# A change to a kernel

A Trainium2 kernel in Tile. Each change is traced through the code before it is run; then its result is given, and at the end why.

## The inputs

From the reference program:

~~~python
D_MODEL = 1024
BATCH = 1
SEQ = 256
DEPTH = 2
DEC_BATCH = 8
DEC_SEQ = 8
PAST_LEN = 2048
PAGE_SIZE = 128
N_META = 16
GLA_HEADS = 4
GLA_DK = D_MODEL // 2 // GLA_HEADS
GLA_DV = D_MODEL // GLA_HEADS
GLA_KEY = GLA_HEADS * GLA_DK
GLA_VAL = GLA_HEADS * GLA_DV
GATE_RANK = 16
GATE_TAU = 16.0
CHUNK = 64
CONV_CH = D_MODEL
CONV_WIDTH = 31
D_FF = 2816
EPS = 1e-6
SPLITS = (GLA_KEY, GLA_KEY, GLA_VAL, GLA_VAL, GATE_RANK, 2 * CONV_CH, D_MODEL, D_MODEL)
D_IN = GLA_KEY * 2 + GLA_VAL * 2 + GATE_RANK + 2 * CONV_CH + 2 * D_MODEL
kernel_name = "gla_conformer_conv_macaron_decode_step"
_first_inputs = setup_inputs
_narrow_inputs = setup_inputs
~~~

The reference program's inputs, by name, type and shape:

~~~text
x_prompt: float32 [1, 256, 1024]
x_sample: float32 [8, 8, 1024]
state_gla: float32 [2, 8, 4, 128, 256]
cache_conv: float32 [2, 8, 30, 1024]
meta_tokens: float32 [16, 1024]
norm_ffn1: float32 [2, 1024]
w_ffn1_gate: float32 [2, 1024, 2816]
w_ffn1_up: float32 [2, 1024, 2816]
w_ffn1_down: float32 [2, 2816, 1024]
norm_mix: float32 [2, 1024]
w_in: float32 [2, 1024, 7184]
w_decay_up: float32 [2, 16, 512]
b_decay: float32 [2, 512]
gla_norm: float32 [2, 1024]
w_dw: float32 [2, 31, 1024]
b_dw: float32 [2, 1024]
conv_norm: float32 [2, 1024]
w_pw: float32 [2, 1024, 1024]
w_out: float32 [2, 1024, 1024]
norm_ffn2: float32 [2, 1024]
w_ffn2_gate: float32 [2, 1024, 2816]
w_ffn2_up: float32 [2, 1024, 2816]
w_ffn2_down: float32 [2, 2816, 1024]
norm_final: float32 [1024]
~~~

## The kernel

This version passes the check below.

~~~python
from contextlib import ExitStack
import numpy as np
import concourse.bass as bass
import concourse.tile as tile
from concourse import mybir
from concourse._compat import with_exitstack
F32 = mybir.dt.float32
F32R = mybir.dt.float32r
U32 = mybir.dt.uint32
AF = mybir.ActivationFunctionType
ALU = mybir.AluOpType
D = 1024
KB = D // 128
DEPTH = 2
META = 16
SEQ = 256
NS = 8
LS = 8
NSAMP = NS * LS
T = SEQ + NSAMP + META
TY = SEQ + NSAMP
TP = 384
PROMPT = META + SEQ
FF = 2816
FB = FF // 128
HEADS = 4
DK = 128
DV = 256
RANK = 16
TAPS = 31
HIST = TAPS - 1
EPS = 1e-6
TAU = 16.0
UP = HIST + PROMPT
US = HIST + LS
UW = UP + NS * US
CHUNK = 128
HALF = CHUNK // 2
NCH = SEQ // CHUNK
O_Q, O_K, O_V, O_G, O_LR = 0, 512, 1024, 2048, 3072
O_A = O_LR + RANK
O_GA = O_A + D
O_MA = O_GA + D
O_MB = O_MA + D
V_F1, V_MIX, V_GLA, V_CN, V_F2, V_BDW = 0, 16, 32, 48, 64, 80
V_FIN = 96
V_DW = 104
NV = V_DW + DEPTH * KB * TAPS
C_ID = 0
C_SEQ = 128
C_CUM = C_SEQ + NS
TAIL = NSAMP + META
N_CUM = 2 * CHUNK + 2 * TAIL
NC_CONST = C_CUM + N_CUM
V_WIDTH = (352, 344, 344)
V_OFF = (0, 336, 680)
def weight_plan():
    plan = []
    for l in range(DEPTH):
        plan += [("gu", l, 1, i) for i in range(2 * FB)]
        plan += [("dn", l, 1, i) for i in range(4 * KB)]
        plan += [("glu", l, 0, i) for i in range(6)]
        plan += [("v", l, O_V, i) for i in range(12)]
        plan += [("glu", l, 0, i) for i in range(6, 2 * KB)]
        plan += [("in", l, O_Q, i) for i in range(4)]
        plan += [("in", l, O_K, i) for i in range(4)]
        plan += [("in", l, O_G, i) for i in range(8)]
        plan += [("in", l, O_MA, i) for i in range(8)]
        plan += [("in", l, O_MB, i) for i in range(8)]
        plan += [("pw", l, 0, i) for i in range(8)]
        plan += [("out", l, 0, i) for i in range(8)]
        plan += [("gu", l, 2, i) for i in range(2 * FB)]
        plan += [("dn", l, 2, i) for i in range(4 * KB)]
    return plan
DN_CUT = (0, 6, 11, 17, 22)
def piece_shape(kind, i):
    if kind == "dn":
        return DN_CUT[i % 4 + 1] - DN_CUT[i % 4], 128
    if kind == "v":
        return KB // 4, V_WIDTH[i // 4]
    return KB, 128
class Clocked:
    def __init__(self, eng, add):
        self.eng = eng
        self.add = add
    def __getattr__(self, name):
        fn = getattr(self.eng, name)
        def call(*args, **kw):
            out = kw["out"] if "out" in kw else args[0]
            n = 1
            for x in out.shape[1:]:
                n *= x
            self.add(n * {"reciprocal": 6.25}.get(name, 1.04) + 110.0)
            return fn(*args, **kw)
        return call
@with_exitstack
def trunk_kernel(ctx, tc, wts, x_in, vecs, consts, masks, wdecay, cache, state,
                 y_out, sp_out, ss_out, u_out):
    nc = tc.nc
    PE, ACT, POOL, SP = nc.tensor, nc.scalar, nc.gpsimd, nc.sync
    clock = {"pe": 0.0, "dve": 0.0}
    def dve_time(t):
        clock["dve"] += t
    DVE = Clocked(nc.vector, dve_time)
    def mm(out, a, b, start, stop):
        n = 1
        for x in b.shape[1:]:
            n *= x
        clock["pe"] += (n / 2.4 + 2.5) * (4 if b.dtype == F32 else 1)
        PE.matmul(out, a, b, start=start, stop=stop)
    cst = ctx.enter_context(tc.tile_pool(name="cst", bufs=1))
    wpool = ctx.enter_context(tc.tile_pool(name="wts", bufs=2))
    tmp = ctx.enter_context(tc.tile_pool(name="tmp", bufs=2))
    psum = ctx.enter_context(tc.tile_pool(name="psum", bufs=4, space=bass.MemoryType.PSUM))
    h = cst.tile([128, KB, T], F32, name="h")
    xh = cst.tile([128, KB, TP], F32R, name="xh")
    xl = cst.tile([128, KB, TP], F32R, name="xl")
    u = cst.tile([128, KB, UW], F32, name="u")
    vec = cst.tile([128, NV], F32, name="vec")
    con = cst.tile([128, NC_CONST], F32, name="con")
    msk = cst.tile([128, 3 * 128], U32, name="msk")
    ones_d = cst.tile([128, 128], F32, name="ones_d")
    ones_v = cst.tile([128, 128], F32, name="ones_v")
    eps = cst.tile([128, 1], F32, name="eps")
    one = cst.tile([128, 1], F32, name="one")
    scratch = cst.tile([128, 1], F32, name="scratch")
    probs = [cst.tile([128, 3, 128], F32, name=f"probs{i}") for i in range(2)]
    ident = con[:, C_ID:C_ID + 128]
    seqm = con[:, C_SEQ:C_SEQ + NS]
    def vcol(base, l, b, n=KB):
        return vec[:, base + l * n + b:base + l * n + b + 1]
    def bank(name, tag="mm", bufs=4):
        return psum.tile([128, 512], F32, tag=tag, name=name, bufs=bufs)
    def row(name, bufs=2, dt=F32):
        return tmp.tile([128, T], dt, tag=name, name=name, bufs=bufs)
    def grp(g):
        return slice(g * 128, (g + 1) * 128)
    class Weights:
        RAW = 4
        SPLIT = 5
        LEAD = 3
        def __init__(self):
            self.plan = weight_plan()
            self.raw = {}
            self.hl = {}
            self.loaded = 0
            self.split_to = 0
            self.at = -1
            self.off = [0]
            for kind, _, _, i in self.plan:
                nk, nw = piece_shape(kind, i)
                self.off.append(self.off[-1] + 128 * nk * nw)
        def load(self, upto):
            while self.loaded <= min(upto, len(self.plan) - 1):
                i = self.loaded
                nk, nw = piece_shape(self.plan[i][0], self.plan[i][3])
                t = wpool.tile([128, 1024], F32, tag="raw", name=f"raw{i}", bufs=self.RAW)
                SP.dma_start(t[:, :nk * nw], wts[self.off[i]:self.off[i + 1]].rearrange("(p c) -> p c", p=128))
                self.raw[i] = t
                self.loaded += 1
        def split(self, upto):
            while self.split_to <= min(upto, len(self.plan) - 1):
                i = self.split_to
                kind = self.plan[i][0]
                nk, nw = piece_shape(kind, self.plan[i][3])
                self.load(i)
                raw = self.raw.pop(i)[:, :nk * nw]
                wh = wpool.tile([128, 1024], F32R, tag="wh", name=f"wh{i}", bufs=self.SPLIT)
                wl = wpool.tile([128, 1024], F32R, tag="wl", name=f"wl{i}", bufs=self.SPLIT)
                ACT.copy(wh[:, :nk * nw], raw)
                eng = DVE if kind in ("gu", "dn", "out") else POOL
                eng.tensor_tensor(out=wl[:, :nk * nw], in0=raw, in1=wh[:, :nk * nw].bitcast(F32), op=ALU.subtract)
                self.hl[i] = [t[:, :nk * nw].rearrange("p (k c) -> p k c", k=nk) for t in (wh, wl)]
                self.split_to += 1
        def use(self, kind):
            self.at += 1
            i = self.at
            assert self.plan[i][0] == kind, (self.plan[i], kind)
            self.split(i + self.LEAD)
            self.load(self.split_to + self.RAW - 1)
            return self.hl.pop(i)
    W = Weights()
    tasks = []
    filler = [None]
    def fill():
        if filler[0] is not None and clock["dve"] + 7000.0 < clock["pe"]:
            if next(filler[0], 0) == 0:
                filler[0] = None
    def tick():
        task = tasks.pop(0) if tasks else None
        if task is not None:
            task()
        fill()
    def mm3(out, w, a, k, start, stop, n, wk=None):
        wk = k if wk is None else wk
        wh, wl = w[0][:, wk], w[1][:, wk]
        ah, al = a[0][:, k, 0:n], a[1][:, k, 0:n]
        mm(out[:, 0:n], wh, ah, start, False)
        mm(out[:, 0:n], wh, al, False, False)
        mm(out[:, 0:n], wl, ah, False, stop)
    X = (xh, xl)
    def proj(out, w, a, n=T):
        for k in range(KB):
            mm3(out, w, a, k, k == 0, k == KB - 1, n)
            tick()
    def proj_pair(o0, o1, w0, w1, a, n=T, ready=KB - 1):
        for o, w in ((o0, w0), (o1, w1)):
            for k in range(ready):
                mm3(o, w, a, k, k == 0, False, n)
        for k in range(ready, KB):
            for o, w in ((o0, w0), (o1, w1)):
                mm3(o, w, a, k, False, k == KB - 1, n)
    class Norm:
        def __init__(self):
            self.sum = None
            self.last = None
        def add(self, src, n=T, eng=POOL):
            if self.sum is None:
                self.sum = tmp.tile([128, TP], F32, tag="ssum", name="ssum", bufs=2)
                POOL.memset(self.sum[:, n:TP], 0.0)
                ACT.activation(self.sum[:, 0:n], src, AF.Square)
            else:
                sq = row("sq", bufs=2)
                ACT.activation(sq[:, 0:n], src, AF.Square)
                eng.tensor_tensor(out=self.sum[:, 0:n], in0=self.sum[:, 0:n], in1=sq[:, 0:n], op=ALU.add)
        def rstd(self, ones, n=T):
            return self.inverse(self.mean_sqrt(ones, n), n)
        def add_last(self, src, n=T):
            self.last = row("sq", bufs=2)
            ACT.activation(self.last[:, 0:n], src, AF.Square)
        def mean_sqrt(self, ones, n=T):
            ps = bank("nrm", "aux", 2)
            mm(ps[:, 0:n], ones, self.sum[:, 0:n], True, self.last is None)
            if self.last is not None:
                mm(ps[:, 0:n], ones, self.last[:, 0:n], False, True)
            sd = row("sd", bufs=1)
            ACT.activation(sd[:, 0:n], ps[:, 0:n], AF.Sqrt, bias=eps)
            return sd
        def inverse(self, sd, n=T):
            r = row("rstd", bufs=2)
            DVE.reciprocal(r[:, 0:n], sd[:, 0:n])
            return r
    def emit_x(b, gcol, norm, n=T, add=True):
        src = h[:, b, 0:n]
        ACT.activation(xh[:, b, 0:n], src, AF.Identity, scale=gcol)
        DVE.scalar_tensor_tensor(out=xl[:, b, 0:n], in0=src, scalar=gcol, in1=xh[:, b, 0:n].bitcast(F32),
                                 op0=ALU.mult, op1=ALU.subtract)
        if add:
            norm.add(src, n)
    def ffn(norm, next_block, n=T, ready=KB - 1, aside=None):
        rstd = None
        with tc.tile_pool(name="ffn", bufs=1, reuse_waits="tile") as fp:
            ah = fp.tile([128, FB, T], F32R, name="act_hi")
            al = fp.tile([128, FB, T], F32R, name="act_lo")
            for j in range(FB):
                pg = bank("pg", *(("mm", 4), ("cv", 1))[j % 3 == 2])
                pu = bank("pu", *(("mm", 4), ("cs", 1))[j % 3 == 2])
                w0 = W.use("gu")
                if j == 8 and aside is not None:
                    aside()
                if j == 0:
                    w1 = W.use("gu")
                    proj_pair(pg, pu, w0, w1, X, n, ready)
                    rstd = norm.rstd(ones_d, n)
                else:
                    proj(pg, w0, X, n)
                DVE.tensor_tensor(out=pg[:, 0:n], in0=pg[:, 0:n], in1=rstd[:, 0:n], op=ALU.mult)
                s = row("gate", bufs=2)
                ACT.activation(s[:, 0:n], pg[:, 0:n], AF.Silu)
                if j:
                    w1 = W.use("gu")
                    proj(pu, w1, X, n)
                DVE.tensor_tensor(out=pu[:, 0:n], in0=pu[:, 0:n], in1=rstd[:, 0:n], op=ALU.mult)
                DVE.tensor_tensor(out=pu[:, 0:n], in0=pu[:, 0:n], in1=s[:, 0:n], op=ALU.mult)
                ACT.copy(ah[:, j, 0:n], pu[:, 0:n])
                DVE.tensor_tensor(out=al[:, j, 0:n], in0=pu[:, 0:n], in1=ah[:, j, 0:n].bitcast(F32),
                                  op=ALU.subtract)
            ACT.activation(scratch, eps, AF.Sqrt)
            for m in range(KB):
                pd = bank("pd")
                for q in range(4):
                    w = W.use("dn")
                    for k in range(DN_CUT[q], DN_CUT[q + 1]):
                        mm3(pd, w, (ah, al), k, k == 0, k == FB - 1, n, k - DN_CUT[q])
                DVE.scalar_tensor_tensor(out=h[:, m, 0:n], in0=pd[:, 0:n], scalar=0.5, in1=h[:, m, 0:n],
                                         op0=ALU.mult, op1=ALU.add)
                next_block(m)
    def u_sample(b):
        return u[:, b, UP:UW].rearrange("p (s w) -> p s w", s=NS)
    def mixer(l, norm, next_block):
        last = l == DEPTH - 1
        n = TY if last else T
        skip = META if last else 0
        clock["pe"] = clock["dve"] = 0.0
        mx, gl, kx = ExitStack(), ExitStack(), ExitStack()
        mp = mx.enter_context(tc.tile_pool(name="mix", bufs=1, reuse_waits="tile"))
        gp = gl.enter_context(tc.tile_pool(name="gla", bufs=1, reuse_waits="tile"))
        kp = kx.enter_context(tc.tile_pool(name="key", bufs=1, reuse_waits="tile"))
        lah = mp.tile([128, 3, 512], F32R, tag="wg", name="lah")
        lal = mp.tile([128, 3, 512], F32R, tag="sb", name="lal")
        qt = gp.tile([128, HEADS, T], F32, name="qt")
        kt = gp.tile([128, HEADS, TP], F32, name="kt")
        kuT = gp.tile([128, 4, HEADS * DK], F32, name="kuT")
        v = gp.tile([128, 3, HEADS * DV], F32, name="v")
        dec = gp.tile([128, HEADS, 2 * NCH + NS], F32, name="dec")
        rT = gp.tile([128, 3], F32, name="rT")
        alr = kp.tile([128, TP], F32R, name="alr")
        wds = kp.tile([128, 512], F32R, name="wds")
        wdec = kp.tile([128, 512], F32, tag="la", name="wdec", bufs=3)
        wdr = kp.tile([128, 512], F32R, tag="la", name="wdr", bufs=3)
        lr = kp.tile([128, 3, RANK], F32, name="lr")
        la = {}
        cum = kp.tile([128, N_CUM], F32R, name="cum")
        lrs = kp.tile([128, 3, 128], F32, name="lrs")
        ku = kp.tile([128, HEADS, TP], F32, name="ku")
        ACT.dma_start(wdec, wdecay[l])
        for t in (kt, ku):
            POOL.memset(t[:, :, T:TP], 0.0)
        POOL.memset(lrs, 0.0)
        for c in (RANK, 64 + RANK):
            POOL.memset(lrs[:, :, c:c + 1], 1.0)
        ACT.copy(cum, con[:, C_CUM:])
        ACT.copy(wds[0:64], wdec[0:64])
        ACT.copy(wdr[64:128], wdec[64:128])
        POOL.tensor_tensor(out=wds[64:128], in0=wdec[64:128], in1=wdr[64:128].bitcast(F32), op=ALU.subtract)
        POOL.memset(kuT[0:64, 3], 0.0)
        cnorm = Norm()
        ready = [0]
        def conv_gen():
            for b in range(KB):
                while b >= ready[0]:
                    yield 1
                acc = bank("acc", "cv", 1)
                acs = bank("acs", "cs", 1)
                us = u_sample(b)
                accs = acs[:, 0:NSAMP].rearrange("p (s w) -> p s w", s=NS)
                for i in range(TAPS):
                    wcol = vec[:, V_DW + (l * KB + b) * TAPS + i:V_DW + (l * KB + b) * TAPS + i + 1]
                    for o, src in ((acc[:, skip:PROMPT], u[:, b, skip + i:PROMPT + i]), (accs, us[:, :, i:i + LS])):
                        if i == 0:
                            DVE.tensor_scalar(out=o, in0=src, scalar1=wcol, scalar2=vcol(V_BDW, l, b),
                                              op0=ALU.mult, op1=ALU.add)
                        else:
                            DVE.scalar_tensor_tensor(out=o, in0=src, scalar=wcol, in1=o, op0=ALU.mult, op1=ALU.add)
                    if i == TAPS - 1:
                        ACT.copy(u[:, b, 0:SEQ], acc[:, META:PROMPT])
                        ACT.copy(u[:, b, SEQ:TY], acs[:, 0:NSAMP])
                        if not last:
                            ACT.copy(u[:, b, TY:T], acc[:, 0:META])
                        cnorm.add(u[:, b, 0:n], n)
                    yield 1
        conv = conv_gen()
        def decay_lr():
            for c in (0, 64):
                ACT.copy(lrs[:, :, c:c + RANK].bitcast(F32R), lr)
            POOL.tensor_tensor(out=lrs[:, :, 32:32 + RANK], in0=lr, in1=lrs[:, :, 0:RANK], op=ALU.subtract)
        def decay_alr():
            pt = bank("plr", "aux", 2)
            for g in range(3):
                PE.transpose(pt[:, grp(g)], lrs[:, g], ident)
                clock["pe"] += 108.0
            ACT.copy(alr, pt[:, :TP])
        pz = {}
        def decay_z(g):
            pz[g] = bank("pz", *(("aux", 2) if g < 2 else ("mm", 4)))
            mm(pz[g], alr[:, grp(g)], wds, True, True)
            la[g] = kp.tile([128, 512], F32, tag="la", name="la", bufs=3)
            ACT.activation(la[g], pz[g], AF.Abs)
        def decay_exp():
            for g in range(3):
                ACT.activation(la[g], la[g], AF.Exp, scale=-1.0)
        def decay_ln():
            for g in range(3):
                ACT.activation(la[g], la[g], AF.Ln, bias=one)
        def decay_min(g):
            DVE.scalar_tensor_tensor(out=la[g], in0=pz[g], scalar=0.0, in1=la[g], op0=ALU.min, op1=ALU.subtract)
        def decay_split(g):
            ACT.copy(lah[:, g], la[g])
            POOL.tensor_tensor(out=lal[:, g], in0=la[g], in1=lah[:, g].bitcast(F32), op=ALU.subtract)
        def cumulate(out, hd, g):
            hs = slice(hd * DK, (hd + 1) * DK)
            m = cum[:, 0:2 * CHUNK] if g < NCH else cum[:, 2 * CHUNK:N_CUM]
            mm(out, lah[:, g, hs], m, True, False)
            mm(out, lal[:, g, hs], m, False, True)
        def decay_prompt(hd):
            pb = bank("pb", "aux", 2)
            for g in range(NCH):
                cumulate(pb[:, 2 * g * CHUNK:2 * (g + 1) * CHUNK], hd, g)
            v4 = pb.rearrange("p (g x c) -> p g x c", g=NCH, x=2)
            for dst, x, sign in ((qt, 0, 1.0), (kt, 0, -1.0), (ku, 1, 1.0)):
                ACT.activation(dst[:, hd, 0:SEQ].rearrange("p (g c) -> p g c", g=NCH), v4[:, :, x], AF.Exp,
                               scale=sign / TAU)
            ACT.activation(dec[:, hd, 0:2 * NCH], pb[:, CHUNK - 1::CHUNK], AF.Exp, scale=1.0 / TAU)
        def decay_tail(h0):
            pb = bank("pbt", "aux", 2)
            for e in range(2):
                cumulate(pb[:, 2 * e * TAIL:2 * (e + 1) * TAIL], h0 + e, NCH)
            v4 = pb[:, 0:4 * TAIL].rearrange("p (h x c) -> p h x c", h=2, x=2)
            hh = slice(h0, h0 + 2)
            for dst, x, sign in ((qt, 0, 1.0), (kt, 0, -1.0), (ku, 1, 1.0)):
                ACT.activation(dst[:, hh, SEQ:T], v4[:, :, x], AF.Exp, scale=sign / TAU)
            ACT.activation(dec[:, hh, 2 * NCH:], v4[:, :, 0, LS - 1:NSAMP:LS], AF.Exp, scale=1.0 / TAU)
        def decay_end():
            POOL.memset(ku[:, :, CHUNK - 1:SEQ:CHUNK], 1.0)
        def v_proj(i):
            nw = V_WIDTH[i]
            pv = [bank("pv") for _ in range(3)]
            for c in range(4):
                wh, wl = W.use("v")
                for g in range(3):
                    for k in range(2):
                        kk = 2 * c + k
                        mm(pv[g][:, :nw], xh[:, kk, grp(g)], wh[:, k], kk == 0, False)
                        mm(pv[g][:, :nw], xl[:, kk, grp(g)], wh[:, k], False, False)
                        mm(pv[g][:, :nw], xh[:, kk, grp(g)], wl[:, k], False, kk == KB - 1)
                        tick()
            nv = nw - (RANK if i == 0 else 0)
            if i == 0:
                for g in range(3):
                    ACT.activation(lr[:, g], pv[g][:, nv:nw], AF.Identity, scale=rT[:, g:g + 1])
            for g in range(3):
                ACT.activation(v[:, g, V_OFF[i]:V_OFF[i] + nv], pv[g][:, :nv], AF.Identity, scale=rT[:, g:g + 1])
        shared = {}
        def glu_block(j):
            pa, pg = bank("pa"), bank("pga")
            w0 = W.use("glu")
            if j == 0:
                w1 = W.use("glu")
                proj_pair(pg, pa, w0, w1, X)
                shared["rstd"] = norm.rstd(ones_d)
                pt = bank("rT", "aux", 2)
                for g in range(3):
                    mm(pt[:, g:g + 1], norm.sum[:, grp(g)], ones_d[:, 0:1], True, True)
                sT = tmp.tile([128, 3], F32, tag="sT", name="sT", bufs=1)
                ACT.activation(sT, pt[:, 0:3], AF.Sqrt, bias=eps)
                DVE.reciprocal(rT, sT)
            else:
                proj(pg, w0, X)
            DVE.tensor_tensor(out=pg[:, :T], in0=pg[:, :T], in1=shared["rstd"], op=ALU.mult)
            s = row("gate", bufs=2)
            ACT.activation(s, pg[:, :T], AF.Sigmoid)
            if j:
                w1 = W.use("glu")
                proj(pa, w1, X)
            DVE.tensor_tensor(out=pa[:, :T], in0=pa[:, :T], in1=shared["rstd"], op=ALU.mult)
            DVE.tensor_tensor(out=u[:, j, HIST:HIST + META], in0=pa[:, TY:T], in1=s[:, TY:T], op=ALU.mult)
            DVE.tensor_tensor(out=u[:, j, HIST + META:UP], in0=pa[:, :SEQ], in1=s[:, :SEQ], op=ALU.mult)
            DVE.tensor_tensor(
                out=u_sample(j)[:, :, HIST:US],
                in0=pa[:, SEQ:TY].rearrange("p (s w) -> p s w", s=NS),
                in1=s[:, SEQ:TY].rearrange("p (s w) -> p s w", s=NS), op=ALU.mult)
            SP.dma_start(u_out[l, j], u[:, j])
            ready[0] = j + 1
            if j == 0:
                filler[0] = conv
        for j in range(3):
            glu_block(j)
        rstd = shared["rstd"]
        v_proj(0)
        at = {0: decay_lr, 6: decay_alr, 14: decay_exp, 18: decay_ln, 70: decay_end}
        for g in range(3):
            at.update({10 + g: lambda g=g: decay_z(g), 24 + g: lambda g=g: decay_min(g),
                       32 + 2 * g: lambda g=g: decay_split(g)})
        for hd in range(HEADS):
            at[48 + 3 * hd] = lambda hd=hd: decay_prompt(hd)
        at.update({60: lambda: decay_tail(0), 64: lambda: decay_tail(2)})
        tasks.extend([at.get(k) for k in range(71)])
        v_proj(1)
        v_proj(2)
        for j in range(3, KB):
            glu_block(j)
        assert not tasks
        for hd in range(HEADS):
            pq = bank("pq")
            proj(pq, W.use("in"), X, n)
            DVE.scalar_tensor_tensor(out=pq[:, 0:n], in0=pq[:, 0:n], scalar=DK ** -0.5, in1=rstd[:, 0:n],
                                     op0=ALU.mult, op1=ALU.mult)
            DVE.tensor_tensor(out=qt[:, hd, 0:n], in0=pq[:, 0:n], in1=qt[:, hd, 0:n], op=ALU.mult)
        def transposes(hd):
            pt = bank("ptr", "aux", 2)
            for g in range(3):
                PE.transpose(pt[:, grp(g)], ku[:, hd, grp(g)], ident)
                clock["pe"] += 108.0
            hs = slice(hd * DK, (hd + 1) * DK)
            ACT.copy(kuT[:, 0:3, hs], pt[:, :384].rearrange("p (g d) -> p g d", g=3))
            ACT.copy(kuT[64:128, 3, hs], pt[64:128, grp(2)])
        for hd in range(HEADS):
            pk = bank("pk")
            proj(pk, W.use("in"), X)
            DVE.tensor_tensor(out=pk[:, :T], in0=pk[:, :T], in1=rstd, op=ALU.mult)
            DVE.tensor_tensor(out=kt[:, hd, :T], in0=pk[:, :T], in1=kt[:, hd, :T], op=ALU.mult)
            DVE.tensor_tensor(out=ku[:, hd, :T], in0=pk[:, :T], in1=ku[:, hd, :T], op=ALU.mult)
            tasks.extend([None] * (7 if hd else 17) + [lambda hd=hd: transposes(hd)])
        def gate_block(b, fn, dst):
            pg = bank("pgate")
            proj(pg, W.use("in"), X, n)
            DVE.tensor_tensor(out=pg[:, 0:n], in0=pg[:, 0:n], in1=rstd[:, 0:n], op=ALU.mult)
            if dst is not None:
                ACT.activation(dst[:, b, 0:n], pg[:, 0:n], fn)
            else:
                s = row("gate", bufs=2)
                ACT.activation(s[:, 0:n], pg[:, 0:n], fn)
                POOL.tensor_tensor(out=wg[:, b, 0:n], in0=wg[:, b, 0:n], in1=s[:, 0:n], op=ALU.mult)
        wg = mp.tile([128, KB, T], F32, tag="wg", name="wg")
        sb = mp.tile([128, KB, T], F32, tag="sb", name="sb")
        gate_block(0, AF.Silu, wg)
        gate_block(1, AF.Silu, wg)
        gate_block(2, AF.Silu, wg)
        while tasks:
            tick()
        kx.close()
        hp = gl.enter_context(tc.tile_pool(name="heads", bufs=1, reuse_waits="tile"))
        s0 = {}
        def load_s0(i):
            if i < 2 * HEADS:
                t = hp.tile([128, NS // 2, DV], F32, tag="s0", name="s0", bufs=3)
                SP.dma_start(t, state[l, i // 2, i % 2])
                s0[i] = t
        for i in range(3):
            load_s0(i)
        def scores(hd, st):
            ps = bank("sc")
            for g in range(3):
                e = min((g + 1) * 128, n)
                mm(ps[:, g * 128:e], kt[:, hd, grp(g)], qt[:, hd, g * 128:e], True, True)
            DVE.copy_predicated(probs[hd % 2].rearrange("p g c -> p (g c)")[:, :n], msk[:, :n], ps[:, :n])
        def prompt_state(hd, st, part):
            ks = slice(hd * DK, (hd + 1) * DK)
            vs = slice(hd * DV, (hd + 1) * DV)
            pu = bank("upd", "aux", 2)
            if part == 0:
                sp = st["sp"] = hp.tile([128, 2 * NCH, DV], F32, tag="sp", name="sp", bufs=1)
                mm(pu[:, 0:DV], kuT[:, 3, ks], v[:, 2, vs], True, True)
                ACT.activation(sp[:, 0], pu[:, 0:DV], AF.Identity, scale=dec[:, hd, 1:2])
                return
            sp = st["sp"]
            for g in range(NCH):
                mm(pu[:, g * DV:(g + 1) * DV], kuT[:, g, ks], v[:, g, vs], True, True)
            for g in range(NCH):
                if g:
                    ACT.activation(sp[:, 2 * g], sp[:, 2 * g - 1], AF.Identity, scale=dec[:, hd, 2 * g + 1:2 * g + 2])
                DVE.scalar_tensor_tensor(out=sp[:, 2 * g + 1], in0=sp[:, 2 * g], scalar=dec[:, hd, 2 * g:2 * g + 1],
                                         in1=pu[:, g * DV:(g + 1) * DV], op0=ALU.mult, op1=ALU.add)
            SP.dma_start(sp_out[l, hd], sp[:, 2 * NCH - 1])
        def prompt_out(hd, st, vb):
            sp = st["sp"]
            pr = probs[hd % 2]
            o = st["o", vb] = bank("o")
            vs = slice(hd * DV + vb * 128, hd * DV + (vb + 1) * 128)
            ss = slice(vb * 128, (vb + 1) * 128)
            for g in range(NCH):
                mm(o[:, grp(g)], v[:, g, vs], pr[:, g], True, False)
                mm(o[:, grp(g)], sp[:, 2 * g, ss], qt[:, hd, grp(g)], False, True)
            mm(o[:, SEQ:n], v[:, 2, vs], pr[:, 2, 0:n - SEQ], True, False)
        def mask_ku(hd, st):
            km = st["km"] = hp.tile([64, NS, DK], F32, tag="km", name="km", bufs=1)
            src = kuT[0:64, 2, hd * DK:(hd + 1) * DK]
            POOL.tensor_tensor(out=km, in0=src.unsqueeze(1).to_broadcast([64, NS, DK]),
                               in1=seqm[0:64].unsqueeze(2).to_broadcast([64, NS, DK]), op=ALU.mult)
        def sample_out(hd, st, half, vb):
            t = s0[2 * hd + half]
            for i in range(NS // 2):
                s = half * (NS // 2) + i
                cs = slice(SEQ + s * LS, SEQ + (s + 1) * LS)
                mm(st["o", vb][:, cs], t[:, i, vb * 128:(vb + 1) * 128], qt[:, hd, cs], False, s == NS - 1)
        def sample_state(hd, st, p):
            km = st["km"]
            pus = [bank("upds", "aux", 2) for _ in range(2)]
            for e in range(2):
                for half in range(2):
                    s = half * (NS // 2) + 2 * p + e
                    r = slice(32 * half, 32 * half + 32)
                    mm(pus[half][:, e * DV:(e + 1) * DV], km[r, s], v[r, 2, hd * DV:(hd + 1) * DV], True, True)
            for half in range(2):
                t = s0[2 * hd + half]
                for e in range(2):
                    i = 2 * p + e
                    s = half * (NS // 2) + i
                    DVE.scalar_tensor_tensor(out=t[:, i], in0=t[:, i], scalar=dec[:, hd, 2 * NCH + s:2 * NCH + s + 1],
                                             in1=pus[half][:, e * DV:(e + 1) * DV], op0=ALU.mult, op1=ALU.add)
            if p == 1:
                for half in range(2):
                    SP.dma_start(ss_out[l, hd, half], s0.pop(2 * hd + half))
                    load_s0(2 * hd + half + 3)
        def head_evict(hd, st):
            ot = st["ot"] = hp.tile([128, 2, T], F32, tag="ot", name="ot", bufs=1)
            st["n"] = Norm()
            for vb in range(2):
                ACT.copy(ot[:, vb, 0:n], st["o", vb][:, 0:n])
                st["n"].add(ot[:, vb, 0:n], n)
        def head_norm_a(hd, st):
            st["sd"] = st["n"].mean_sqrt(ones_v, n)
        def head_norm_b(hd, st):
            r = st["n"].inverse(st["sd"], n)
            ot = st["ot"]
            for vb in range(2):
                b = 2 * hd + vb
                DVE.scalar_tensor_tensor(out=ot[:, vb, 0:n], in0=ot[:, vb, 0:n], scalar=vcol(V_GLA, l, b),
                                         in1=r[:, 0:n], op0=ALU.mult, op1=ALU.mult)
                POOL.tensor_tensor(out=wg[:, b, 0:n], in0=wg[:, b, 0:n], in1=ot[:, vb, 0:n], op=ALU.mult)
        hs = [{} for _ in range(HEADS)]
        def head_start(hd):
            st = hs[hd]
            return {0: lambda: (scores(hd, st), mask_ku(hd, st)), 1: lambda: prompt_state(hd, st, 0),
                    2: lambda: prompt_state(hd, st, 1)}
        def head_tasks(hd):
            st = hs[hd]
            at = {
                0: lambda: prompt_out(hd, st, 0),
                3: lambda: prompt_out(hd, st, 1),
                7: lambda: sample_out(hd, st, 0, 0),
                9: lambda: sample_out(hd, st, 0, 1),
                11: lambda: sample_out(hd, st, 1, 0),
                13: lambda: (sample_out(hd, st, 1, 1), head_evict(hd, st)),
                15: lambda: sample_state(hd, st, 0),
                18: lambda: sample_state(hd, st, 1),
            }
            if hd:
                at[5] = lambda: head_norm_a(hd - 1, hs[hd - 1])
                at[10] = lambda: head_norm_b(hd - 1, hs[hd - 1])
            if hd + 1 < HEADS:
                at.update({21 + k: f for k, f in head_start(hd + 1).items()})
            else:
                at[23] = lambda: head_norm_a(hd, st)
                at[28] = lambda: head_norm_b(hd, st)
            return [at.get(k) for k in range(29)]
        at = head_start(0)
        tasks.extend([at.get(k) for k in range(9)])
        for hd in range(HEADS):
            tasks.extend(head_tasks(hd))
        for b in range(3, KB):
            gate_block(b, AF.Silu, wg)
        for b in range(KB):
            gate_block(b, AF.Sigmoid, None)
        cn = {}
        def conv_norm_a():
            cn["sd"] = cnorm.mean_sqrt(ones_d, n)
        def conv_norm_b():
            cn["r"] = cnorm.inverse(cn["sd"], n)
        def conv_scale(b):
            cb = u[:, b, 0:n]
            DVE.scalar_tensor_tensor(out=cb, in0=cb, scalar=vcol(V_CN, l, b), in1=cn["r"][:, 0:n],
                                     op0=ALU.mult, op1=ALU.mult)
        def conv_act():
            for b in range(KB):
                ACT.activation(u[:, b, 0:n], u[:, b, 0:n], AF.Silu)
        def conv_split(b):
            cb = u[:, b, 0:n]
            ACT.copy(cn["ch"][:, b, 0:n], cb)
            DVE.tensor_tensor(out=cn["cl"][:, b, 0:n], in0=cb, in1=cn["ch"][:, b, 0:n].bitcast(F32), op=ALU.subtract)
        for b in range(KB):
            if b == 2:
                while next(conv, 0):
                    pass
                filler[0] = None
                while tasks:
                    tick()
                gl.close()
                lp = mx.enter_context(tc.tile_pool(name="late", bufs=1, reuse_waits="tile"))
                cn["ch"] = lp.tile([128, KB, T], F32R, name="ch")
                cn["cl"] = lp.tile([128, KB, T], F32R, name="cl")
                mh = lp.tile([128, KB, T], F32R, name="mh")
                ml = lp.tile([128, KB, T], F32R, name="ml")
                tasks.extend([None] * 7 + [conv_norm_a, None, None, None, conv_norm_b, None, None])
                for c in range(KB):
                    tasks.extend([lambda c=c: conv_scale(c), None])
                tasks.append(conv_act)
                for c in range(KB):
                    tasks.append(lambda c=c: conv_split(c))
            gate_block(b, AF.Sigmoid, sb)
        while tasks:
            tick()
        C = (cn["ch"], cn["cl"])
        def merge(b, pp):
            DVE.tensor_tensor(out=pp[:, 0:n], in0=pp[:, 0:n], in1=sb[:, b, 0:n], op=ALU.mult)
            DVE.tensor_tensor(out=pp[:, 0:n], in0=pp[:, 0:n], in1=wg[:, b, 0:n], op=ALU.add)
            ACT.copy(mh[:, b, 0:n], pp[:, 0:n])
            DVE.tensor_tensor(out=ml[:, b, 0:n], in0=pp[:, 0:n], in1=mh[:, b, 0:n].bitcast(F32),
                              op=ALU.subtract)
        p0, p1 = bank("pw"), bank("pw")
        w0, w1 = W.use("pw"), W.use("pw")
        proj_pair(p0, p1, w0, w1, C, n)
        merge(0, p0)
        merge(1, p1)
        for b in range(2, KB):
            pp = bank("pw")
            proj(pp, W.use("pw"), C, n)
            merge(b, pp)
        def residual(b, po):
            DVE.tensor_tensor(out=h[:, b, 0:n], in0=po[:, 0:n], in1=h[:, b, 0:n], op=ALU.add)
            next_block(b)
        M = (mh, ml)
        p0, p1 = bank("po"), bank("po")
        w0, w1 = W.use("out"), W.use("out")
        proj_pair(p0, p1, w0, w1, M, n)
        residual(0, p0)
        residual(1, p1)
        for b in range(2, KB):
            po = bank("po")
            proj(po, W.use("out"), M, n)
            residual(b, po)
        mx.close()
    with tc.manual_schedule():
        SP.dma_start(vec[:, :V_DW], vecs[:, :V_DW])
        SP.dma_start(h[:, 0:2], x_in[:, 0:2])
        W.load(1)
        SP.dma_start(h[:, 2:5], x_in[:, 2:5])
        SP.dma_start(h[:, 5:KB], x_in[:, 5:KB])
        W.load(W.RAW - 1)
        DVE.memset(eps, EPS)
        DVE.memset(ones_d, 1.0 / D)
        DVE.memset(ones_v, 1.0 / DV)
        ACT.activation(scratch, eps, AF.Square)
        DVE.memset(one, 1.0)
        for p in probs:
            DVE.memset(p, 0.0)
        def block_to(base, l, n=T):
            nm = Norm()
            return nm, (lambda b: emit_x(b, vcol(base, l, b), nm, n))
        def side_loads(l):
            ACT.dma_start(u, cache[l])
            if l == 0:
                SP.dma_start(con, consts)
                SP.dma_start(msk, masks)
                SP.dma_start(vec[:, V_DW:], vecs[:, V_DW:])
                zero = tmp.tile([128, KB], F32, tag="zero", name="zero", bufs=1)
                DVE.memset(zero, 0.0)
                for t in (xh, xl):
                    ACT.copy(t[:, :, T:TP], zero.unsqueeze(2).to_broadcast([128, KB, TP - T]))
        norm = Norm()
        for b in range(KB):
            emit_x(b, vcol(V_F1, 0, b), norm, add=False)
            if b == 1:
                W.split(1)
        W.split(2)
        for b in range(KB):
            norm.add(h[:, b], eng=DVE)
        for l in range(DEPTH):
            n = TY if l == DEPTH - 1 else T
            nxt, to = block_to(V_MIX, l)
            ffn(norm, to, ready=KB - 1 if l else 2, aside=lambda: side_loads(l))
            norm = nxt
            nxt, to = block_to(V_F2, l, n)
            mixer(l, norm, to)
            norm = nxt
            if l + 1 < DEPTH:
                nxt, to = block_to(V_F1, l + 1)
            else:
                nxt = Norm()
                to = lambda b, nm=nxt: (nm.add if b < KB - 1 else nm.add_last)(h[:, b, 0:TY], TY)
            ffn(norm, to, n)
            norm = nxt
        r = norm.rstd(ones_d, TY)
        for b in range(KB):
            DVE.scalar_tensor_tensor(out=h[:, b, 0:TY], in0=h[:, b, 0:TY], scalar=vec[:, V_FIN + b:V_FIN + b + 1],
                                     in1=r[:, 0:TY], op0=ALU.mult, op1=ALU.mult)
            SP.dma_start(y_out[:, b], h[:, b, 0:TY])
def kernel(**inputs):
    import concourse.bacc as bacc
    from concourse.bass_utils import run_bass_kernel_spmd
    a = {k: np.asarray(v) for k, v in inputs.items()}
    f32 = np.float32
    def blocks(w):
        k, n = w.shape
        return w.reshape(k // 128, 128, n).transpose(1, 0, 2)
    win = [blocks(a["w_in"][l]) for l in range(DEPTH)]
    sq = {("pw", l): blocks(a["w_pw"][l]) for l in range(DEPTH)}
    sq.update({("out", l): blocks(a["w_out"][l]) for l in range(DEPTH)})
    ffw = {(l, f, x): blocks(a[f"w_ffn{f}_{x}"][l])
           for l in range(DEPTH) for f in (1, 2) for x in ("gate", "up", "down")}
    flat = []
    for kind, l, off, i in weight_plan():
        nk, nw = piece_shape(kind, i)
        if kind == "gu":
            src = ffw[l, off, ("gate", "up")[i % 2]][:, :, i // 2 * 128:(i // 2 + 1) * 128]
        elif kind == "dn":
            m, c = divmod(i, 4)
            src = ffw[l, off, "down"][:, DN_CUT[c]:DN_CUT[c + 1], m * 128:(m + 1) * 128]
        elif kind == "glu":
            o = (O_GA, O_A)[i % 2] + i // 2 * 128
            src = win[l][:, :, o:o + 128]
        elif kind == "v":
            m, c = divmod(i, 4)
            ks = slice(c * nk, (c + 1) * nk)
            src = win[l][:, ks, off + V_OFF[m]:off + (V_OFF + (HEADS * DV,))[m + 1]]
            if m == 0:
                src = np.concatenate([src, win[l][:, ks, O_LR:O_LR + RANK]], axis=2)
        elif kind == "in":
            src = win[l][:, :, off + i * nw:off + (i + 1) * nw]
        else:
            src = sq[kind, l][:, :, i * nw:(i + 1) * nw]
        assert src.shape == (128, nk, nw)
        flat.append(src.reshape(-1))
    wts = np.concatenate(flat)
    tok = np.concatenate([a["x_prompt"][0], a["x_sample"].reshape(NSAMP, D), a["meta_tokens"]], axis=0)
    x_in = np.ascontiguousarray(tok.T.reshape(KB, 128, T).transpose(1, 0, 2))
    def cols(v):
        return v.reshape(-1, 128).T
    vecs = np.empty((128, NV), f32)
    for base, name in ((V_F1, "norm_ffn1"), (V_MIX, "norm_mix"), (V_GLA, "gla_norm"), (V_CN, "conv_norm"),
                       (V_F2, "norm_ffn2"), (V_BDW, "b_dw")):
        vecs[:, base:base + 16] = cols(a[name])
    vecs[:, V_FIN:V_FIN + 8] = cols(a["norm_final"])
    vecs[:, V_DW:] = a["w_dw"].reshape(DEPTH, TAPS, KB, 128).transpose(3, 0, 2, 1).reshape(128, -1)
    consts = np.zeros((128, NC_CONST), f32)
    consts[:, C_ID:C_ID + 128] = np.eye(128, dtype=f32)
    pos = np.arange(CHUNK)
    src_pos, dst_pos = pos[:, None], pos[None, :]
    cumw = consts[:, C_CUM:]
    cumw[:, 0:CHUNK] = (np.where((src_pos >= HALF) & (src_pos <= dst_pos), 1, 0)
                        - np.where((src_pos < HALF) & (src_pos > dst_pos), 1, 0))
    cumw[:, CHUNK:2 * CHUNK] = src_pos > dst_pos
    cumw[:, 2 * CHUNK - 1] = pos < HALF
    for lo, c in [(i * LS, LS) for i in range(NS)] + [(NSAMP, META)]:
        r = slice(lo, lo + c)
        cumw[r, 2 * CHUNK + lo:2 * CHUNK + lo + c] = src_pos[:c] <= dst_pos[:, :c]
        cumw[r, 2 * CHUNK + TAIL + lo:2 * CHUNK + TAIL + lo + c] = src_pos[:c] > dst_pos[:, :c]
    for s in range(NS):
        consts[s * LS:(s + 1) * LS, C_SEQ + s] = 1
    tri = np.triu(np.ones((CHUNK, CHUNK), np.uint32))
    masks = np.zeros((128, 3, 128), np.uint32)
    for g in range(NCH):
        masks[:, g] = tri
    masks[64:64 + META, 2, 64:64 + META] = tri[:META, :META]
    for s in range(NS):
        r = slice(s * LS, (s + 1) * LS)
        masks[r, 2, r] = tri[:LS, :LS]
    wdec = np.zeros((DEPTH, 128, HEADS * DK), f32)
    for c in (0, 32, 64):
        wdec[:, c:c + RANK] = a["w_decay_up"]
    for c in (0, 64):
        wdec[:, c + RANK] = a["b_decay"]
    cache = np.zeros((DEPTH, 128, KB, UW), f32)
    cc = a["cache_conv"].reshape(DEPTH, NS, HIST, KB, 128).transpose(0, 4, 3, 1, 2)
    cache[:, :, :, UP:].reshape(DEPTH, 128, KB, NS, US)[...] = 0
    cview = cache[:, :, :, UP:].reshape(DEPTH, 128, KB, NS, US).copy()
    cview[..., :HIST] = cc
    cache[:, :, :, UP:] = cview.reshape(DEPTH, 128, KB, NS * US)
    state = np.ascontiguousarray(
        a["state_gla"].reshape(DEPTH, 2, NS // 2, HEADS, DK, DV).transpose(0, 3, 1, 4, 2, 5))
    feeds = {
        "wts": wts, "x_in": x_in, "vecs": vecs,
        "consts": consts, "masks": masks.reshape(128, 384), "wdecay": wdec, "cache": cache, "state": state,
    }
    outs = {
        "y": (128, KB, TY), "sp": (DEPTH, HEADS, DK, DV),
        "ss": (DEPTH, HEADS, 2, DK, NS // 2, DV), "u": (DEPTH, KB, 128, UW),
    }
    nc = bacc.Bacc("TRN2", target_bir_lowering=False, num_devices=1)
    args = [nc.dram_tensor(f"in_{k}", v.shape, mybir.dt.from_np(v.dtype), kind="ExternalInput").ap()
            for k, v in feeds.items()]
    args += [nc.dram_tensor(f"out_{k}", s, F32, kind="ExternalOutput").ap() for k, s in outs.items()]
    with tile.TileContext(nc) as tc:
        trunk_kernel(tc, *args)
    res = run_bass_kernel_spmd(nc, [{f"in_{k}": v for k, v in feeds.items()}], core_ids=[0]).results[0]
    y = np.asarray(res["out_y"]).transpose(2, 1, 0).reshape(TY, D)
    ub = np.asarray(res["out_u"])
    up = ub[:, :, :, UP - HIST:UP].transpose(0, 3, 1, 2).reshape(DEPTH, 1, HIST, D)
    us = ub[:, :, :, UP:].reshape(DEPTH, KB, 128, NS, US)[..., US - HIST:]
    us = us.transpose(0, 3, 4, 1, 2).reshape(DEPTH, NS, HIST, D)
    sp = np.asarray(res["out_sp"]).reshape(DEPTH, 1, HEADS, DK, DV)
    ss = np.asarray(res["out_ss"]).transpose(0, 2, 4, 1, 3, 5).reshape(DEPTH, NS, HEADS, DK, DV)
    c = np.ascontiguousarray
    return (c(y[:SEQ].reshape(1, SEQ, D)), c(y[SEQ:].reshape(NS, LS, D)), c(sp), c(up), c(ss), c(us))
~~~

## The check

Each version is built for the chip and then run in the instruction-level simulator with its race detector on. The run must end, and the outputs must be finite and agree with the reference within bounds. A version can fail by a data race, a semaphore race, a deadlock, NaN or inf, wrong values, a read of memory that it has not written, or a refusal by the build. The simulator fills memory that was never written with NaN and refuses most reads of bytes that still belong to an earlier tile. Tile gives a tile its slot at its first write; tiles of one tag take their slots in the order in which the code first writes them, while other ready work may be reordered; a deadlock over slots is found when the kernel is built.

## Change 1, to the kernel above

~~~diff
--- before.py
+++ after.py
@@ -51,7 +51,8 @@
 C_CUM = C_SEQ + NS
 TAIL = NSAMP + META
 N_CUM = 2 * CHUNK + 2 * TAIL
-NC_CONST = C_CUM + N_CUM
+C_PLACE = C_CUM + N_CUM
+NC_CONST = C_PLACE + NSAMP
 V_WIDTH = (352, 344, 344)
 V_OFF = (0, 336, 680)
 def weight_plan():
@@ -127,6 +128,7 @@
     probs = [cst.tile([128, 3, 128], F32, name=f"probs{i}") for i in range(2)]
     ident = con[:, C_ID:C_ID + 128]
     seqm = con[:, C_SEQ:C_SEQ + NS]
+    place = con[:, C_PLACE:C_PLACE + NSAMP]
     def vcol(base, l, b, n=KB):
         return vec[:, base + l * n + b:base + l * n + b + 1]
     def bank(name, tag="mm", bufs=4):
@@ -300,7 +302,7 @@
         lal = mp.tile([128, 3, 512], F32R, tag="sb", name="lal")
         qt = gp.tile([128, HEADS, T], F32, name="qt")
         kt = gp.tile([128, HEADS, TP], F32, name="kt")
-        kuT = gp.tile([128, 4, HEADS * DK], F32, name="kuT")
+        kuT = gp.tile([128, 3, HEADS * DK], F32, name="kuT")
         v = gp.tile([128, 3, HEADS * DV], F32, name="v")
         dec = gp.tile([128, HEADS, 2 * NCH + NS], F32, name="dec")
         rT = gp.tile([128, 3], F32, name="rT")
@@ -319,11 +321,10 @@
         POOL.memset(lrs, 0.0)
         for c in (RANK, 64 + RANK):
             POOL.memset(lrs[:, :, c:c + 1], 1.0)
-        ACT.copy(cum, con[:, C_CUM:])
+        ACT.copy(cum, con[:, C_CUM:C_CUM + N_CUM])
         ACT.copy(wds[0:64], wdec[0:64])
         ACT.copy(wdr[64:128], wdec[64:128])
         POOL.tensor_tensor(out=wds[64:128], in0=wdec[64:128], in1=wdr[64:128].bitcast(F32), op=ALU.subtract)
-        POOL.memset(kuT[0:64, 3], 0.0)
         cnorm = Norm()
         ready = [0]
         def conv_gen():
@@ -482,8 +483,7 @@
                 PE.transpose(pt[:, grp(g)], ku[:, hd, grp(g)], ident)
                 clock["pe"] += 108.0
             hs = slice(hd * DK, (hd + 1) * DK)
-            ACT.copy(kuT[:, 0:3, hs], pt[:, :384].rearrange("p (g d) -> p g d", g=3))
-            ACT.copy(kuT[64:128, 3, hs], pt[64:128, grp(2)])
+            ACT.copy(kuT[:, :, hs], pt[:, :384].rearrange("p (g d) -> p g d", g=3))
         for hd in range(HEADS):
             pk = bank("pk")
             proj(pk, W.use("in"), X)
@@ -516,6 +516,9 @@
                 t = hp.tile([128, NS // 2, DV], F32, tag="s0", name="s0", bufs=3)
                 SP.dma_start(t, state[l, i // 2, i % 2])
                 s0[i] = t
+        qz = [hp.tile([128, 2 * (128 + LS)], F32, name=f"qz{i}") for i in range(2)]
+        for t in qz:
+            POOL.memset(t, 0.0)
         for i in range(3):
             load_s0(i)
         def scores(hd, st):
@@ -530,7 +533,7 @@
             pu = bank("upd", "aux", 2)
             if part == 0:
                 sp = st["sp"] = hp.tile([128, 2 * NCH, DV], F32, tag="sp", name="sp", bufs=1)
-                mm(pu[:, 0:DV], kuT[:, 3, ks], v[:, 2, vs], True, True)
+                mm(pu[:, 0:DV], kuT[NSAMP:NSAMP + 32, 2, ks], v[NSAMP:NSAMP + 32, 2, vs], True, True)
                 ACT.activation(sp[:, 0], pu[:, 0:DV], AF.Identity, scale=dec[:, hd, 1:2])
                 return
             sp = st["sp"]
@@ -557,12 +560,22 @@
             src = kuT[0:64, 2, hd * DK:(hd + 1) * DK]
             POOL.tensor_tensor(out=km, in0=src.unsqueeze(1).to_broadcast([64, NS, DK]),
                                in1=seqm[0:64].unsqueeze(2).to_broadcast([64, NS, DK]), op=ALU.mult)
-        def sample_out(hd, st, half, vb):
-            t = s0[2 * hd + half]
-            for i in range(NS // 2):
-                s = half * (NS // 2) + i
-                cs = slice(SEQ + s * LS, SEQ + (s + 1) * LS)
-                mm(st["o", vb][:, cs], t[:, i, vb * 128:(vb + 1) * 128], qt[:, hd, cs], False, s == NS - 1)
+        def spread_q(hd):
+            v4 = qz[hd % 2].rearrange("p (h x) -> p h x", h=2)[:, :, 0:128].rearrange("p h (j c) -> p h j c", c=32)
+            POOL.tensor_copy(out=v4[:, :, :, 0:LS],
+                             in_=qt[:, hd, SEQ:TY].rearrange("p (h j t) -> p h j t", h=2, t=LS))
+        def sample_out(hd, st):
+            po = bank("pso", "aux", 2)
+            for half in range(2):
+                for j in range(NS // 2):
+                    c = 32 * (half * (NS // 2) + j)
+                    mm(po[32 * j:32 * j + 32, 0:DV], qz[hd % 2][:, c:c + 32], s0[2 * hd + half][:, j],
+                       half == 0, half == 1)
+            os = st["os"] = hp.tile([128, 2, T], F32, tag="ot", name="os", bufs=1).rearrange("p a t -> p (a t)")
+            ACT.copy(os[:, 0:DV], po[:, 0:DV])
+        def sample_place(hd, st):
+            for vb in range(2):
+                mm(st["o", vb][:, SEQ:TY], st["os"][:, vb * 128:(vb + 1) * 128], place, False, True)
         def sample_state(hd, st, p):
             km = st["km"]
             pus = [bank("upds", "aux", 2) for _ in range(2)]
@@ -601,17 +614,15 @@
         hs = [{} for _ in range(HEADS)]
         def head_start(hd):
             st = hs[hd]
-            return {0: lambda: (scores(hd, st), mask_ku(hd, st)), 1: lambda: prompt_state(hd, st, 0),
+            return {0: lambda: (scores(hd, st), spread_q(hd), mask_ku(hd, st)), 1: lambda: prompt_state(hd, st, 0),
                     2: lambda: prompt_state(hd, st, 1)}
         def head_tasks(hd):
             st = hs[hd]
             at = {
                 0: lambda: prompt_out(hd, st, 0),
                 3: lambda: prompt_out(hd, st, 1),
-                7: lambda: sample_out(hd, st, 0, 0),
-                9: lambda: sample_out(hd, st, 0, 1),
-                11: lambda: sample_out(hd, st, 1, 0),
-                13: lambda: (sample_out(hd, st, 1, 1), head_evict(hd, st)),
+                6: lambda: sample_out(hd, st),
+                11: lambda: (sample_place(hd, st), head_evict(hd, st)),
                 15: lambda: sample_state(hd, st, 0),
                 18: lambda: sample_state(hd, st, 1),
             }
@@ -806,7 +817,7 @@
     consts[:, C_ID:C_ID + 128] = np.eye(128, dtype=f32)
     pos = np.arange(CHUNK)
     src_pos, dst_pos = pos[:, None], pos[None, :]
-    cumw = consts[:, C_CUM:]
+    cumw = consts[:, C_CUM:C_CUM + N_CUM]
     cumw[:, 0:CHUNK] = (np.where((src_pos >= HALF) & (src_pos <= dst_pos), 1, 0)
                         - np.where((src_pos < HALF) & (src_pos > dst_pos), 1, 0))
     cumw[:, CHUNK:2 * CHUNK] = src_pos > dst_pos
@@ -817,6 +828,10 @@
         cumw[r, 2 * CHUNK + TAIL + lo:2 * CHUNK + TAIL + lo + c] = src_pos[:c] > dst_pos[:, :c]
     for s in range(NS):
         consts[s * LS:(s + 1) * LS, C_SEQ + s] = 1
+    for s in range(NS):
+        for t in range(LS):
+            half, j = divmod(s, NS // 2)
+            consts[32 * j + LS * half + t, C_PLACE + s * LS + t] = 1
     tri = np.triu(np.ones((CHUNK, CHUNK), np.uint32))
     masks = np.zeros((128, 3, 128), np.uint32)
     for g in range(NCH):
~~~

### Trace

1. The hunks in order.
- Constants: `C_PLACE = C_CUM + N_CUM`, and `NC_CONST` grows by 64 columns. `con` gets a `place` view.
- `kuT` goes from 4 groups to 3. Its memset and the `kuT[64:128, 3, hs]` copy go, and the `cum` copy is bounded.
- Pool `heads` gets `qz0` and `qz1`, each [128, 272] F32, zeroed by POOL.
- `prompt_state` part 0 contracts rows 64:96 of group 2.
- `spread_q` copies `qt` into `qz`. `sample_out` writes an `aux` bank `pso` and then `os`, a tile of tag `ot` (bufs=1). `sample_place` is new.
- Tasks: `sample_out` sits at 6, and `sample_place` with `head_evict` at 11.
- Host: `cumw` is bounded and the placement matrix is filled.

2. Constants. C_CUM = 136 and N_CUM = 256 + 160 = 416, so C_PLACE = 552 and NC_CONST = 616. `con[:, C_CUM:C_CUM + N_CUM]` is 416 columns, the width of `cum`. The host slice is equally bounded, so `cumw[:, 2 * CHUNK - 1]` and the tail columns land as before. The whole of `con` is loaded by `SP.dma_start(con, consts)`, so `place` is written before use. This closes.

3. Does the meta state lose or gain rows? Group 2 covers columns 256..383, and meta tokens 320..335 become rows 64..79. Rows 80..95 come from `ku[:, :, T:TP]`, which is zeroed by `POOL.memset(t[:, :, T:TP], 0.0)`. The matching `v` rows come from `xh` and `xl` pads filled from `zero`, scaled by a finite `rT` because the sum pad is zero and `eps` is added. The extra products are 0. Both operands start at partition 64, a legal row tile. No remaining line names `kuT` group 3. This closes.

4. `qz` indexing. The view has h stride 136, j stride 32 and t in 0..7.
- Sample s=0 (h=0, j=0) goes to columns 0..7, and the read window is c=0..31, offset 0.
- s=5 (h=1, j=1) goes to 136+32 = 168..175. The window is c = 32*5 = 160..191, offset 8.
- s=7 goes to 232..239, in window 224..255, offset 8.

Output row is therefore 32*j + 8*half + t, exactly the row set by `consts[32 * j + LS * half + t, C_PLACE + s * LS + t] = 1`. The other columns stay zero from the memset, and the last window ends at 256 of 272. The POOL copy touches only SBUF. This closes.

5. Do the eight matmuls in `pso` destroy each other's bits? Half 0 has start on quadrants 0, 1, 2, 3, and half 1 accumulates on the same quadrants. The Trainium skill's PSUM page says `first_mm` clears the bank only on the 32-partition quadrants written, so start on quadrant 1 leaves quadrant 0's bits set. Output starts 0/32/64/96 are legal column tiles, and different column tiles may share a bank. All 128 rows and 256 columns are written before `ACT.copy(os[:, 0:DV], po[:, 0:DV])`. This closes.

6. `sample_place`: lhsT is `os[:, vb*128:...]` [128,128], rhs is `place` [128,64], and the output is `o[:, SEQ:TY]`. `prompt_out` ends with start=True on SEQ:n, which sets those bits, and no start follows in that bank before task 11. Accumulation is correct, and unused rows of `os` are zero times finite state. Values are right if the instructions run.

7. Space, in bytes per partition.
- `cst`: 10752 + 24576 + 19392 + 2400 + 2464 + 1536 + 1024 + 96 + 3072 = 65312.
- `wts`: 16384 + 40960 = 57344.
- `tmp`: 3072 + 2688 + 1344 + 2688 + 2688 + 64 = 12544.
- `mix`: 21504.
- `gla`: 5376 + 6144 + 6144 + 12288 + 192 + 32 = 30176.
- `heads`: 12288 + 4096 + 4096 + 2688 + 2176 = 25344.

The total is 212224, against about 208 KiB from the skill's SBUF page. About 600 bytes remain, so it fits narrowly by this count. PSUM tags are unchanged: 4 + 2 + 1 + 1 = 8 banks.

8. Tag `ot`, bufs=1. Which tiles are first written, and when is each last used?
- Head 0: `os`(0) at task 6, read at 11; then `ot`(0) is written at 11 by `head_evict`.
- `ot`(0) is used by `head_norm_b(hd - 1, ...)`, which sits at `at[10]` of head 1.
- Head 1: `os`(1) is first written at task 6, four ticks before `ot`(0)'s last readers.

Before the change the next `ot` was written at task 13, after task 10. Now `os`(1) needs the only slot while `ot`(0) still has future accessors. Is this only a delay, or a cycle?

9. What stands between on the engines? The task list is empty before `head_start(0)`'s tasks are put in, and the silu blocks from b=3 begin with the first of them. Tasks are 9 for the start and 29 per head, so head 1's task 6 is tick 9 + 29 + 6 = 44 and its task 10 is tick 48. Each `proj` has 8 ticks, so `W.use("in")` falls between ticks 47 and 48.
- That use runs `split(i + 3)`: `ACT.copy(wh...)`, then for kind "in" a POOL subtraction reading `wh`.
- The gate block ending at tick 47 also issues `ACT.activation(s...)` and a POOL multiply of `wg` by `s`.

In code order ACT holds `os`(1) copy, gate activation, `wh` copy. POOL holds the gate multiply, the split subtraction, then the `wg` multiply that reads `ot`(0).

10. Closing the loop. The `os`(1) copy waits for `ot`(0)'s release. The release needs the POOL multiply of tick 48. POOL reaches that only after its gate multiply and subtraction, which wait for ACT results queued behind the `os`(1) copy. With each engine in the order of the code, as `tc.manual_schedule()` suggests, this is a closed cycle.

Head 2 has ticks 73..77, with no multiple of 8 inside. Head 3 has 102..106 and crosses 104, so the same cycle recurs there.

11. Could reordering release it? `head_norm_b(0)` does not depend on `os`(1): `sd` is written at task 5, and its POOL multiply needs only `ot`(0) and `wg`. If ACT or POOL work may overtake freely, the slot frees and the copy merely waits. How far `manual_schedule` allows this is not in the printed lines. The unchanged tags inspected (`sp`, `km`, the old `ot`, `la`) all finish the old tile before the new tile's first write.

12. Other places. `pso` holds an `aux` bank until the `os` copy, and `nrm` from task 5 holds the other only until its Sqrt. `head_norm_b` takes no bank, so this adds no second cycle by itself. `km`, `sp` and `s0` keep their order, and `qz` alternates by head.

13. Weighing. Arithmetic, operand legality, written bytes and space close. The one fault is the single `ot` slot: `os`(1) is claimed at task 6 while `ot`(0) lives until task 10, with ACT and POOL work interlocked between. The forecast is a slot deadlock found by the build. A pass remains possible only if the scheduler lets the norm work overtake.

Verdict before the run: it deadlocks (chance of passing: 20 in 100).

### Result

The version deadlocked.

~~~text
DeadlockException: Deadlock detected!
Tile os_4663 (needed by I-4664, InstTensorCopy from kernel.py::575) is waiting for a slot of tag 'ot' of pool 'heads' (bufs=1); all of that tag's slots are held by ot_4429.
Tile raw128_4691 (needed by I-4692, InstDMACopy from kernel.py::160) is waiting for a slot of tag 'raw' of pool 'wts' (bufs=4); all of that tag's slots are held by raw124_4402, raw125_4470, raw126_4557, raw127_4619.
Tile acc_4739 (needed by I-4741, InstTensorScalarPtr from kernel.py::95) is waiting for a slot of tag 'cv' of pool 'psum' (bufs=1); all of that tag's slots are held by acc_4449.
If the tiles on a line above must be live at the same time, raise bufs= for their tag or give some of them another tag.
  line 868, in kernel: with tile.TileContext(nc) as tc:
~~~

## Trying a fix

Steps 8 to 10 found it: os_4663, written by the copy in `sample_out`, wants the one `ot` slot held by ot_4429. The `raw` and `acc` lines are stalls behind it. With the other tasks left in place, the first write of `os` must follow `head_norm_b` at task 10; a tag of its own would overrun step 7's space.

~~~diff
--- before.py
+++ after.py
@@ -622,6 +622,6 @@
                 0: lambda: prompt_out(hd, st, 0),
                 3: lambda: prompt_out(hd, st, 1),
-                6: lambda: sample_out(hd, st),
-                11: lambda: (sample_place(hd, st), head_evict(hd, st)),
+                11: lambda: sample_out(hd, st),
+                13: lambda: (sample_place(hd, st), head_evict(hd, st)),
                 15: lambda: sample_state(hd, st, 0),
                 18: lambda: sample_state(hd, st, 1),
~~~

With `sample_out` at 11, the multiply reading the previous head's `ot` at 10 comes first in code. `sample_place` at 13 reads `os` before `head_evict` writes `ot`, so the slot passes in order. Both `o` banks live until 13, as before the change, and updates at 15 still follow the state reads. Space is unchanged, about 600 bytes spare by count. The remaining risk is a fault in the quadrant matmuls or that narrow fit, hidden so far. Chance of passing: 86 in 100.

The patched version passed the check.

The run confirms that with `sample_out` after `head_norm_b` the build completes and the check passes, the quadrant matmuls and narrow space included; the patched version was not run on a chip. It cures the fault, at the price of a later `sample_out` and `o` banks held two tasks longer than in the change. "must follow `head_norm_b` at task 10" fixes the order, while 10 itself is only where the code puts it.

## Why change 1 failed

The rule, from `bufs=1` and the order of the code, which `tc.manual_schedule()` keeps on each engine: a tile's first write may come before the slot's last reader only if neither that reader nor anything it needs is queued behind that write. Before the change the slot's next write came three tasks after that reader. Here ACT stood blocked at the `os` copy, and POOL's work ahead of the reader needed later ACT results.

On a chip. The build stops while the instructions are being ordered, so no program exists and nothing reaches a chip.

The trace in hindsight. The forecast of the trace was right. Steps 8 to 10 decided it. Recounting gives ticks 44 and 48 for head 1, and 212224 bytes in step 7.

One clause of step 11 is false: POOL overtaking alone would not free the slot. The gate block ending at tick 47 is the sigmoid block `b=0`, whose POOL multiply writes `wg[:, 0]`, and the first POOL multiply of `head_norm_b` for head 0 reads that same block. It therefore needs that sigmoid whatever the POOL order, and only ACT work overtaking the `os` copy could have helped.

Steps 10 and 11 left open how far `manual_schedule` lets work overtake; the result settles that it did not free this slot. The message does not print the POOL link. The recurrence at head 3 lies behind the first stop and was not shown by itself. The patched version removes it by the same shift: the reader sits at ticks 48 and 106 for heads 1 and 3, and the `os` write at 49 and 107.

To carry over. When a change gives a new tile the tag of a `bufs=1` tile, compare its first write with the old tile's last reader in code order. If the reader comes later, check whether it needs, directly or through its engine's queue, work queued behind that write.
